# A change to a kernel

A Trainium2 kernel in raw Bass. Each change is traced through the code before it is run; then its result is given, and at the end why.

## The inputs

From the reference program:

~~~python
D_MODEL = 1024
BATCH = 1
SEQ = 2048
DEPTH = 1
DEC_BATCH = 8
DEC_SEQ = 4
PAST_LEN = 2048
PAGE_SIZE = 128
W_GROUP = D_MODEL // 4
D_MIX = 4 * W_GROUP
N_HEADS = 4
HEAD_DIM = W_GROUP // N_HEADS
N_IN_COLS = 9 * W_GROUP
CONV_A = 4
CONV_B = 3
RGLRU_C = 8.0
POOL_WINDOWS = (2, 4, 8, 16)
POOL_BUF = max(POOL_WINDOWS) - 1
POOL_GROUP = W_GROUP // len(POOL_WINDOWS)
D_FF = 4 * D_MODEL
Q_BLOCK = 128
SB_BIAS_INIT = -7.0
ALPHA = (2.0 * DEPTH) ** 0.25
BETA = (8.0 * DEPTH) ** -0.25
LN_EPS = 1e-5
kernel_name = "hybrid_parallel_heads_decode_step"
~~~

The reference program's inputs, by name, type and shape:

~~~text
x_prompt: float32 [1, 2048, 1024]
x_sample: float32 [8, 4, 1024]
cache_k: float32 [1, 160, 128, 4, 64]
cache_v: float32 [1, 160, 128, 4, 64]
state_rglru_h: float32 [1, 8, 256]
state_conv_a: float32 [1, 8, 3, 256]
state_conv_b: float32 [1, 8, 2, 256]
state_pool: float32 [1, 8, 15, 256]
page_table: int32 [8, 16]
ln_in_g: float32 [1024]
ln_in_b: float32 [1024]
w_in: float32 [1, 1024, 2304]
conv_a_w: float32 [1, 4, 256]
conv_a_b: float32 [1, 256]
lru_wa: float32 [1, 4, 64, 64]
lru_ba: float32 [1, 256]
lru_wx: float32 [1, 4, 64, 64]
lru_bx: float32 [1, 256]
lru_lambda: float32 [1, 256]
conv_b_w: float32 [1, 3, 256]
sb_bias: float32 [1, 4]
pool_w: float32 [1, 4, 64, 64]
pool_scale: float32 [1, 256]
w_out: float32 [1, 1024, 1024]
ln1_g: float32 [1, 1024]
ln1_b: float32 [1, 1024]
w_ff1: float32 [1, 1024, 4096]
w_ff2: float32 [1, 4096, 1024]
ln2_g: float32 [1, 1024]
ln2_b: float32 [1, 1024]
~~~

## The kernel

This version passes the check below. Parts that the changes do not touch are left out, as marked.

~~~python
from contextlib import ExitStack, contextmanager
import numpy as np
import concourse.bass as bass
from concourse import mybir
F32 = mybir.dt.float32
F32R = mybir.dt.float32r
I32 = mybir.dt.int32
ACT = mybir.ActivationFunctionType
ALU = mybir.AluOpType
P = 128
D = 1024
KT = D // P
SEQ = 2048
DECB, DECT = 8, 4
SMP = DECB * DECT
TOK = SEQ + SMP
BLK = 416
NB = TOK // BLK
ROW = 104
# ... lines 20 to 35 left out
HD = 64
NH = 4
PAGE = 128
NPG = 16
PAST = NPG * PAGE
RING = 4
# ... lines 42 to 44 left out
CHW = 512
# ... lines 46 to 48 left out
BUFA, BUFB, BUFP = 3, 2, 15
# ... lines 50 to 55 left out
PCW, PCB, PBA, PBX, PLAM, PBW, PSC, PINV, NPV = 0, 4, 5, 6, 7, 8, 11, 12, 13
# ... lines 57 to 101 left out
SETS = [(c, h, a) for c in range(CH) for h in range(NH) for a in range(c, -1, -1)]
N_SETS, N_UNITS = len(SETS), 4 * len(SETS)
FIRST = [SETS.index((c, h, c)) for c in range(CH) for h in range(NH)]
FINAL = [SETS.index((c, h, 0)) for c in range(CH) for h in range(NH)]
# ... lines 106 to 109 left out
for _b, _n in enumerate(SHARE):
# ... lines 111 to 118 left out
P_AT = {pb: j for j, pb in enumerate(P_STEPS)}
STG = 4
STORES = [16 * len(range(u, N_P, STG)) for u in range(STG)]
PORD = [(XA, 0), (GA, 0), (XA, 1), (GA, 1), (XB, 0), (GC, 0), (GB, 0), (XP, 0), (XB, 1), (GC, 1), (GB, 1), (XP, 1)] + [
    (g, c) for g in (K, V, Q) for c in (0, 1)]
# ... lines 124 to 130 stand in the diff
LASTW = SEQ - (NB - 1) * BLK
SUNITS = 2 * 4 * DECB
K_AT, V_AT = 10, 33
# ... lines 134 to 143 left out
def build(nc, x_all, w_all, pvec, lnp, rows2, gates_a, gates_x, poolw, sbh, sbr, masks, ident_d, ck, cv, ptab,
          st_h, st_a, st_b, st_p, y_out, kv_out, so_out):
    ctx = ExitStack()
    with ctx:
        def sb(name, shape, dt=F32, stack=ctx):
            return stack.enter_context(nc.sbuf_tensor(name, shape, dt))
# ... lines 150 to 154 left out
        PS = ctx.enter_context(nc.psum_tensor("PS", [P, 8, 512], F32))
# ... lines 156 to 159 left out
        pv = sb("pv", [P, 2, NPV])
        ln_gb = sb("ln_gb", [P, 4, KT])
        mask = sb("mask", [P, DECT + 32])
        hs = sb("hs", [P, 2, DECB])
        bias_h = sb("bias_h", [P, NH + 1])
        nbias_h = sb("nbias_h", [P, NH + 1])
# ... lines 166 to 169 left out
        rstd = sb("rstd", [P, 4])
        nmr = sb("nmr", [P, 4])
# ... lines 172 to 179 stand in the diff
        with ExitStack() as e1:
            xha = sb("x_hi", [P, NB - 1, KT, BLK], F32R, e1)
            xla = sb("x_lo", [P, NB - 1, KT, BLK], F32R, e1)
            stage = sb("stage", [P, STG, BLK], F32, e1)
            with ExitStack() as e:
# ... lines 185 to 189 left out
                    rows_a = sb("rows_a", [P, NR, D], F32, f)
                    xf = sb("x_full", [P, 4, BLK], F32, f)
# ... lines 192 to 198 stand in the diff
                    at = sb("a_t", [P, BLK], F32, f)
                    ah_ = sb("a_state", [P, 2, BLK], F32, f)
# ... lines 201 to 203 left out
                    bu = sb("b_u", [P, LASTW + BUFB + DECB * (BUFB + DECT)], F32, f)
                    bo = sb("b_out", [P, BLK], F32, f)
                    dx = sb("d_x", [P, 2, LASTW + BUFP + DECB * (BUFP + DECT)], F32, f)
                    d1 = sb("d_sum_a", [P, LASTW + BUFP + DECB * (BUFP + DECT)], F32, f)
                    d2 = sb("d_sum_b", [P, LASTW + BUFP + DECB * (BUFP + DECT)], F32, f)
                    d5 = sb("d_mean", [P, BLK], F32, f)
# ... lines 210 to 215 stand in the diff
            return xla[:, b, :, :] if b < NB - 1 else xlb[:, :, :]
        def x_rows(b):
# ... lines 218 to 222 left out
        with ExitStack() as e:
# ... lines 224 to 228 left out
            hl = sb("h_lo", [P, KT, BLK], F32R, e)
            acc = sb("mlp_sum", [P, KT, BLK], F32, e)
# ... lines 231 to 236 stand in the diff
                pg = sb("pages", [P, RING, 4 * 2 * P], F32, e3)
            with ExitStack() as e3:
                yin = sb("y_block", [P, KT, BLK], F32, e3)
                sb("behind_y", [P, NR * D - KT * BLK], F32, e3)
                with ExitStack() as e4:
                    kst = sb("k_rows", [P, CHW], F32, e4)
                    khl = sb("k_hi_lo", [P, 2, 2, CHW], F32R, e4)
                    vst = sb("v_rows", [HD, CHW], F32, e4)
                    vhl = sb("v_hi_lo", [P, 4, P], F32R, e4)
                    qst = sb("q_rows", [P, CHW], F32, e4)
# ... lines 247 to 251 left out
                    ytm = sb("y_low_part", [HD, CHW], F32, e4)
                    ych = sb("y_head", [HD, CHW], F32, e4)
                with ExitStack() as e4:
                    ghl = sb("pages_hi_lo", [P, 2, 2, 4 * 2 * P], F32R, e4)
                    sS = sb("s_sample", [P, PAST + SMP], F32, e4)
                    kqs = sb("qkv_sample", [P, 6, SMP], F32, e4)
# ... lines 258 to 262 left out
                    with ExitStack() as e5:
                        nS = sb("n_sample", [P, PAST + SMP + 1], F32, e5)
                        qw = sb("q_windows", [P, 2368], F32R, e5)
                        zS = sb("z_sample", [P, CHW], F32, e5)
                        zlow = sb("z_low_part", [P, CHW], F32, e5)
                    with ExitStack() as e5:
                        wsp = sb("wT_sample", [P, NPG, DECB, 32], F32R, e5)
# ... lines 270 to 284 left out
        s_act, s_dve, s_pool = sem("act_own"), sem("dve_own"), sem("pool_own")
# ... lines 286 to 290 left out
        s_axc, s_agp, s_agev, s_aact, s_amade = sem("a_conv_made"), sem("a_gates_done"), sem("a_gates_evacuated"), sem("a_act_done"), sem("ya_made")
        s_bmade = sem("yb_made")
        s_dmean, s_dgp, s_dev = sem("d_mean_made"), sem("d_product_done"), sem("yd_made")
# ... lines 294 to 297 left out
        s_pt = sem("page_table_in")
# ... lines 299 to 301 left out
        s_pg = [sem(f"pages_in{n}") for n in range(RING)]
# ... lines 303 to 324 left out
        def wait_apart(eng, sem, value):
            eng.wait_ge(sem, value)
            eng.nop(nofuse=True)
# ... lines 328 to 330 left out
            def up(self, ins):
                ins.then_inc(self.sem, 1)
                self.n += 1
            def sync(self):
                wait_apart(self.eng, self.sem, self.base + self.n)
            def op(self, ins):
                self.up(ins)
                self.sync()
# ... lines 339 to 348 left out
        def _(sp):
# ... lines 350 to 357 left out
            def load_rows(b):
                if b >= 2:
                    sp.wait_ge(s_bt, (b - 1) * KT)
                for j in range(NR):
                    at = b * BLK + j * ROW
                    sp.dma_start(x_rows(b)[0:ROW, j, :], x_all[at:at + ROW]).then_inc(s_xin[b % 2], 16)
# ... lines 364 to 381 left out
            const(pv[:, :, :], pvec)
            const(mask[:, :], masks)
            const(bias_h[:, 0:NH], sbh)
            const(bias_h[:, NH:NH + 1], sbr)
# ... lines 386 to 403 left out
            for c in range(2):
                for n, src in enumerate((gates_a, gates_x, poolw)):
                    for h in range(2):
                        const(gsel[HD * h:HD * h + HD, c, n, HD * h:HD * h + HD], src[2 * c + h])
            assert n_const[0] == CONST_ALL
            for j in range((NB - 1) * GRP, N_P):
                p, b = P_STEPS[j]
                store_stage(j)
                if b == NB - 1 and p < 2:
# ... lines 413 to 419 stand in the diff
                sp.wait_ge(m, 16 * NB * 2)
            def load_weights(n):
                sp.wait_ge(s_wl, n + (NC_IN - 1))
                sp.dma_start(raw[:, n % 2, :], w_all[tile_at(n)]).then_inc(s_raw[n % 2], 16)
            load_weights(2)
            load_weights(3)
# ... lines 426 to 431 stand in the diff
                if w:
                    sp.wait_ge(s_qlo, w)
                for half in range(2):
                    sp.dma_start(qst[HD * half:HD * half + HD, :], rows).then_inc(s_qin, 16)
            def load_k(v):
                c, h, a = SETS[v]
                rows = kv_out[h // 2, HD * (h % 2):HD * (h % 2) + HD, a * CHW:(a + 1) * CHW]
                if v:
                    sp.wait_ge(s_klo, v)
                for half in range(2):
                    sp.dma_start(kst[HD * half:HD * half + HD, :], rows).then_inc(s_kin2, 16)
            def load_v(v):
# ... lines 444 to 446 left out
                sp.dma_start(vst[:, :], kv_out[2 + h // 2, HD * (h % 2):HD * (h % 2) + HD, a * CHW:(a + 1) * CHW]).then_inc(s_vin2, 16)
            def attention(tau):
# ... lines 449 to 454 left out
                if tau % 4 == 3 and (tau - 7) // 4 in FINAL:
                    w = FINAL.index((tau - 7) // 4)
                    c, h = divmod(w, NH)
                    sp.wait_ge(s_yc, w + 1)
                    sp.dma_start(y_d[4 + h // 2, HD * (h % 2):HD * (h % 2) + HD, c * CHW:(c + 1) * CHW], ych[:, :]).then_inc(s_yc_st, 16)
            def cols(b):
                return slice(b * BLK, (b + 1) * BLK)
# ... lines 462 to 483 left out
            def sample_inputs():
                sp.wait_ge(s_yc_st, 16 * CH * NH)
                sp.wait_ge(s_pt, 16)
                for c in range(2):
                    for n, src in enumerate((proj_d[AT[Q, c]], kv_out[c], kv_out[2 + c])):
                        sp.dma_start(kqs[:, 2 * n + c, :], src[:, SEQ:TOK]).then_inc(s_kqs, 16)
            def sample_pages(u):
# ... lines 491 to 496 left out
                ids = [sp.value_load(ptb[0:1, b * NPG + c * 4 + g:b * NPG + c * 4 + g + 1], min_val=0, max_val=cv.shape[0] - 1)
                       for g in range(4)]
                if u >= RING:
                    sp.wait_ge(s_ktr if u - RING < 32 else s_glo, u - RING + 1)
                for g, page in enumerate(ids):
                    sp.dma_start(pg[:, u % RING, g * 2 * P:(g + 1) * 2 * P], src[bass.ds(page, 1)].rearrange("o p n -> p (o n)")).then_inc(
                        s_pg[u % RING], 16)
# ... lines 504 to 515 left out
            for n in range(N_STEPS):
# ... lines 517 to 532 left out
                if b == 3:
                    if r == 0:
                        sample_inputs()
                    if r == 9:
# ... lines 537 to 543 stand in the diff
                        for c in range(2):
                            sp.dma_start(y_d[4 + c, :, SEQ:TOK], ycs[:, c, :]).then_inc(s_yst, 16)
            for j in range(NR):
# ... lines 547 to 549 left out
        def _(pe):
# ... lines 551 to 581 left out
                    project(b * GRP + p)
            def a_gates(n):
                pe.wait_ge(s_axc, n + 1)
# ... lines 585 to 591 stand in the diff
                    pe.wait_ge(s_dev, n)
                pe.matmul(PS[:, 5, 0:BLK], gsel[:, n // NB, 2, :], d5[:, :], start=True, stop=True).then_inc(s_dgp, 1)
            pe.wait_ge(s_const, CONST_ALL)
# ... lines 595 to 602 stand in the diff
            pe.wait_ge(s_dev, 2 * NB)
            pe.wait_ge(s_sel, 1)
            def scores(t):
# ... lines 606 to 613 left out
                q = qs[:, (c * NH + h) % 2, i * P:(i + 1) * P]
# ... lines 615 to 627 left out
            def turn_v(v):
# ... lines 629 to 631 left out
                for j in range(4):
                    ins = pe.transpose(PS[:, 4, j * HD:(j + 1) * HD], vst[:, j * P:(j + 1) * P], ident[0:HD, 0:HD])
# ... lines 634 to 660 left out
            def sample_new():
# ... lines 662 to 667 left out
                pe.wait_ge(s_yc, CH * NH)
# ... lines 669 to 675 left out
            def sample_turn(u):
                pe.wait_ge(s_pg[u % RING], 64 * (u // RING + 1))
# ... lines 678 to 731 left out
            def sample(r):
                if r == K_AT - 1:
                    sample_new()
                for u in range(2 * (r - 1 - K_AT), 2 * (r - K_AT)):
                    if 0 <= u < 32:
                        sample_scores(u)
                for u in range(2 * (r - K_AT), 2 * (r - K_AT) + 2):
                    if 0 <= u < 32:
                        sample_turn(u)
                if 0 <= r - (K_AT + 19) < 4:
                    sample_w_turn(r - (K_AT + 19))
                for m in range(2 * (r - 1 - V_AT), 2 * (r - V_AT)):
                    if 0 <= m < 32:
                        sample_values(m)
                if r - V_AT >= 3 and (r - V_AT - 3) % 2 == 0 and (r - V_AT - 3) // 2 < DECB:
                    sample_pairs((r - V_AT - 3) // 2)
# ... lines 748 to 838 left out
        def _(act):
# ... lines 840 to 845 left out
            def norm(src, dst, j, col):
                act.activation(dst, src, ACT.Identity, bias=nmr[0:ROW, col:col + 1], scale=rstd[0:ROW, col:col + 1]).then_inc(s_nat, 1)
# ... lines 848 to 854 left out
            def block_back(b, ks):
                for k in ks:
                    if k % 2 == 0:
# ... lines 858 to 862 left out
                        act.activation(xf[:, k % 4, :], PS[:, 4 + k % 4, 0:BLK], ACT.Identity, bias=ln_gb[:, 1, k:k + 1],
# ... lines 864 to 897 left out
            def a_act(n):
                c, b = divmod(n, NB)
# ... lines 900 to 910 stand in the diff
                act.activation(ag[:, n % 2, :], ag[:, n % 2, :], ACT.Gelu_apprx_tanh).then_inc(s_aact, 1)
            def d_act(n):
                act.wait_ge(s_dgp, n + 1)
                if n:
                    act.wait_ge(s_mst[2], 16 * n)
                act.activation(d6[:, :], PS[:, 5, 0:BLK], ACT.Copy, bias=0.0, scale=pv[:, n // NB, PSC:PSC + 1]).then_inc(s_dev, 1)
            for j in range((NB - 1) * GRP, N_P):
# ... lines 918 to 927 left out
                    split_hi(p + 4)
                if b == NB - 1 and p >= GRP:
# ... lines 930 to 937 stand in the diff
                    act.wait_ge(s_z, 4 * FIRST[w - 1])
                act.activation(qs[:, w % 2, :], qst[:, :], ACT.Copy).then_inc(s_qhi, 1)
# ... lines 940 to 944 left out
            def round_v(v):
# ... lines 946 to 948 left out
                act.activation(vhl[:, :, 0:HD], PS[:, 4, 0:4 * HD].rearrange("p (j d) -> p j d", d=HD), ACT.Copy).then_inc(s_vhi, 1)
            def sigmoids(t):
# ... lines 951 to 955 left out
                act.activation(sP[:, t % 3, 0:w], PS[:, 6, 0:w], ACT.Sigmoid, scale=HD ** -0.5, bias=bias_h[:, h:h + 1])
# ... lines 957 to 959 left out
                act.activation(nP[:, t % 6, 0:w], PS[:, 6, 0:w], ACT.Sigmoid, scale=-HD ** -0.5, bias=nbias_h[:, h:h + 1]).then_inc(s_sn, 1)
# ... lines 961 to 968 left out
            def low_part(w):
# ... lines 970 to 972 left out
                act.activation(ytm[:, :], PS[HD:P, 3, :], ACT.Copy).then_inc(s_ylow, 1)
# ... lines 974 to 1042 left out
            def z_low(e):
# ... lines 1044 to 1049 left out
                half = e % 2
                w = SMP if e < 2 else CHW
                at_ = half * SMP if e < 2 else 0
                act.activation(zlow[HD * half:HD * half + HD, 0:w], PS[HD - HD * half:P - HD * half, 3, at_:at_ + w], ACT.Copy).then_inc(s_zlow, 1)
            def sample_sigmoids(c):
# ... lines 1055 to 1058 left out
                act.activation(nS[:, cols], zS[:, 0:w], ACT.Sigmoid, bias=nbias_h[:, NH:NH + 1], scale=-HD ** -0.5).then_inc(s_sns, 1)
            def pages_hi(u):
# ... lines 1061 to 1063 left out
                else:
                    act.wait_ge(s_pg[u % RING], 64 * (u // RING + 1))
# ... lines 1066 to 1081 left out
            def sample(r):
                if r == K_AT - 1:
                    act.wait_ge(s_vnt, 1)
                    act.activation(vnw[:, 0, :], PS[0:SMP, 4, 0:2 * P], ACT.Copy).then_inc(s_vnh, 1)
                    z_low(0)
                    z_low(1)
                if r == K_AT:
                    sample_sigmoids(-1)
                for u in range(2 * (r - K_AT), 2 * (r - K_AT) + 2):
                    if 0 <= u < 32:
                        pages_hi(u)
                if r - K_AT >= 2 and (r - K_AT - 2) % 2 == 0 and (r - K_AT - 2) // 2 < 8:
                    z_low(2 + (r - K_AT - 2) // 2)
                if r - K_AT >= 5 and (r - K_AT - 5) % 4 == 0 and (r - K_AT - 5) // 4 < 4:
                    sample_sigmoids((r - K_AT - 5) // 4)
                if 0 <= r - (K_AT + 19) < 4:
                    sample_w_hi(r - (K_AT + 19))
                for m in range(2 * (r - V_AT), 2 * (r - V_AT) + 2):
                    if 0 <= m < 32:
                        pages_hi(32 + m)
                if r - V_AT >= 2 and (r - V_AT - 2) % 2 == 0 and (r - V_AT - 2) // 2 < DECB:
                    sample_rows((r - V_AT - 2) // 2)
# ... lines 1104 to 1109 left out
            for n in range(N_STEPS + 1):
                b, r = divmod(n - KT, STEPS_B)
                if 0 <= b < NB - 1 and r == 56:
# ... lines 1113 to 1124 stand in the diff
                    norm1_back(0, range(KT))
                if b >= 0 and n < N_STEPS:
                    if b < NB - 1 and r == 55:
# ... lines 1128 to 1140 left out
        def _(dve):
            own = Tally(dve, s_dve)
            def split_lo(p):
                dve.wait_ge(s_wh, p + 1)
                dve.tensor_tensor(wp_lo(p), raw[:, p % 2, :], wp_hi(p).bitcast(F32), ALU.subtract).then_inc(s_wl, 1)
# ... lines 1146 to 1161 left out
            def block_nmr(b):
# ... lines 1163 to 1167 left out
                dve.scalar_tensor_tensor(out=nmr[0:ROW, :], in0=mv[0:ROW, :, 0], scalar=-1.0, in1=rstd[0:ROW, :], op0=ALU.mult,
                                         op1=ALU.mult).then_inc(s_nmr, 1)
            def block_back(b, ks):
                for k in ks:
                    if k % 2:
# ... lines 1173 to 1177 left out
                        dve.tensor_scalar(xf[:, k % 4, :], PS[:, 4 + k % 4, 0:BLK], ln_gb[:, 0, k:k + 1], ln_gb[:, 1, k:k + 1],
                                          ALU.mult, ALU.add).then_inc(s_xfd, 1)
                        for d in (k - 1, k):
                            dve.wait_ge(s_xh, b * KT + d + 1)
                            dve.tensor_tensor(x_lo(b)[:, d, :], xf[:, d % 4, :], x_hi(b)[:, d, :].bitcast(F32), ALU.subtract).then_inc(s_xl, 1)
            dve.memset(gsel[:, :, :, :], 0.0).then_inc(s_mzero, 1)
            dve.wait_ge(s_tri, 1)
            dve.tensor_copy(above[:, :], tri[:, :])
# ... lines 1186 to 1189 left out
            split_lo(0)
            split_lo(1)
            block_var(1)
            for b in range(NB):
# ... lines 1194 to 1197 left out
                if b == 0:
                    split_lo(2)
                    split_lo(3)
                if b + 2 < NB:
                    block_var(b + 2)
# ... lines 1203 to 1208 stand in the diff
            op(dve.tensor_scalar(nbias_h[:, :], bias_h[:, :], -1.0, None, ALU.mult))
            for b in range(DECB):
                ins = dve.tensor_copy(bmask[:, b, :], mask[:, 0:DECT])
            ins.then_inc(s_bm, 1)
            L = lambda n: lam[:, :, n]
            lamv = pv[:, :, PLAM]
            op(dve.tensor_scalar(L(4), lamv, -1.0, None, ALU.mult))
# ... lines 1216 to 1224 left out
            op(dve.tensor_tensor(L(5), L(5), L(3), ALU.mult))
            op(dve.tensor_tensor(L(5), L(5), L(6), ALU.add))
            op(dve.tensor_tensor(L(5), L(5), L(1), ALU.mult))
            op(dve.scalar_tensor_tensor(out=L(5), in0=L(4), scalar=0.0, in1=L(5), op0=ALU.max, op1=ALU.add))
            dve.tensor_scalar(L(7), L(5), RC / 2, None, ALU.mult).then_inc(s_lam, 1)
            def parts(b):
                return LASTW if b == NB - 1 else BLK
            def conv(dst, src, b, c, col, taps, halo, bias):
                n0 = parts(b)
                for j in range(taps):
                    pairs = [(dst[:, 0:n0], src[:, j:j + n0])]
                    if b == NB - 1:
                        pairs.append((dst[:, n0:BLK].rearrange("p (b t) -> p b t", b=DECB),
                                      ext_at(src, halo)[:, :, j:j + DECT]))
                    for d_, s_ in pairs:
                        if j == 0:
                            own.up(dve.tensor_scalar(d_, s_, pv[:, c, col:col + 1], bias, ALU.mult, ALU.add))
                        else:
                            own.up(dve.scalar_tensor_tensor(out=d_, in0=s_, scalar=pv[:, c, col + j:col + j + 1], in1=d_,
                                                            op0=ALU.mult, op1=ALU.add))
                    own.sync()
            def collect(c, at, src, halo):
                own.up(dve.tensor_copy(so[:, c, at:at + halo], src[:, LASTW:LASTW + halo]))
                own.up(dve.tensor_copy(so[:, c, at + halo:at + halo * (1 + DECB)].rearrange("p (b t) -> p b t", b=DECB),
                                       ext_at(src, halo)[:, :, DECT:]))
            def a_conv(n):
                c, b = divmod(n, NB)
                x = ax[:, n % 2, :]
# ... lines 1253 to 1261 stand in the diff
            def a_rest(n):
                c, b = divmod(n, NB)
                n0 = parts(b)
                h = ah_[:, n % 2, :]
                dve.wait_ge(s_aact, n + 1)
                if n:
# ... lines 1268 to 1274 stand in the diff
                first = ah_[:, (n + 1) % 2, BLK - 1:BLK] if b else 0.0
                own.up(dve.tensor_tensor_scan(h[:, 0:n0], ar[:, 0:n0], aq[:, 0:n0], first, ALU.mult, ALU.add))
                if b == NB - 1:
                    dve.wait_ge(s_hin, 32)
                    for d in range(DECB):
                        ts = slice(n0 + d * DECT, n0 + (d + 1) * DECT)
                        own.up(dve.tensor_tensor_scan(h[:, ts], ar[:, ts], aq[:, ts], hs[:, c, d:d + 1], ALU.mult, ALU.add))
                own.sync()
                if b == NB - 1:
                    own.up(dve.tensor_copy(so[:, c, SO_H:SO_H + 1], h[:, n0 - 1:n0]))
                    own.up(dve.tensor_copy(so[:, c, SO_H + 1:SO_H + 1 + DECB],
                                           h[:, n0:BLK].rearrange("p (b t) -> p b t", b=DECB)[:, :, DECT - 1]))
                dve.tensor_tensor(at[:, :], h[:, :], ag[:, n % 2, :], ALU.mult).then_inc(s_amade, 1)
            def b_mix(n):
# ... lines 1289 to 1294 left out
                own.up(dve.tensor_tensor(bu[:, first:BUFB + n0], bx[:, first:BUFB + n0], bc[:, first:BUFB + n0], ALU.mult))
                if b == NB - 1:
                    new = lambda t: t[:, BUFB + n0:BUFB + BLK].rearrange("p (b t) -> p b t", b=DECB)
                    own.up(dve.tensor_tensor(ext_at(bu, BUFB)[:, :, BUFB:], new(bx), new(bc), ALU.mult))
# ... lines 1299 to 1303 left out
                conv(bo, bu, b, c, PBW, 3, BUFB, 0.0)
                dve.tensor_tensor(bo[:, :], bo[:, :], bg[:, :], ALU.mult).then_inc(s_bmade, 1)
            def d_mix(n):
# ... lines 1307 to 1314 left out
                def wider(dst, src, half, rows):
                    a = 2 * half - 1
                    own.up(dve.tensor_tensor(dst[rows, a:BUFP + n0], src[rows, a:BUFP + n0],
                                             src[rows, a - half:BUFP + n0 - half], ALU.add))
                    if b == NB - 1:
                        d_, s_ = ext_at(dst, BUFP)[rows], ext_at(src, BUFP)[rows]
                        own.up(dve.tensor_tensor(d_[:, :, a:], s_[:, :, a:], s_[:, :, a - half:BUFP + DECT - half], ALU.add))
                    own.sync()
                every, low, high = slice(0, P), slice(0, HD), slice(HD, P)
# ... lines 1324 to 1332 left out
                for rows, t in ((low, d1), (high, d2)):
                    own.up(dve.scalar_tensor_tensor(out=d5[rows, 0:n0], in0=t[rows, BUFP:BUFP + n0], scalar=pv[rows, c, PINV:PINV + 1],
                                                    in1=x[rows, BUFP:BUFP + n0], op0=ALU.mult, op1=ALU.subtract))
                    if b == NB - 1:
                        own.up(dve.scalar_tensor_tensor(out=d5[rows, n0:BLK].rearrange("p (b t) -> p b t", b=DECB),
                                                        in0=ext_at(t, BUFP)[rows][:, :, BUFP:], scalar=pv[rows, c, PINV:PINV + 1],
                                                        in1=ext_at(x, BUFP)[rows][:, :, BUFP:], op0=ALU.mult, op1=ALU.subtract))
                own.sync()
                if b == 0:
                    for rows, t in ((low, d1), (high, d2)):
                        own.up(dve.tensor_tensor(d5[rows, 0:16], t[rows, BUFP:BUFP + 16], mask[rows, DECT + 16 * c:DECT + 16 * c + 16],
                                                 ALU.mult))
# ... lines 1345 to 1360 stand in the diff
                    d_mix(D_AT[j])
            split_lo(NC_IN + 1)
            dve.sem_inc(s_sodone, 1)
            def round_q(w):
                dve.wait_ge(s_qhi, w + 1)
                dve.tensor_tensor(qs[HD:P, w % 2, :], qst[HD:P, :], qs[HD:P, w % 2, :].bitcast(F32), ALU.subtract).then_inc(s_qlo, 1)
            def round_k(v):
                dve.wait_ge(s_khi, v + 1)
                dve.tensor_tensor(khl[:, v % 2, 1, :], kst[:, :], khl[:, v % 2, 0, :].bitcast(F32), ALU.subtract).then_inc(s_klo, 1)
            def round_v(v):
                dve.wait_ge(s_vhi, v + 1)
                dve.tensor_tensor(vhl[:, :, HD:P], PS[:, 4, 0:4 * HD].rearrange("p (j d) -> p j d", d=HD), vhl[:, :, 0:HD].bitcast(F32),
                                  ALU.subtract).then_inc(s_vlo, 1)
            def scan(t):
# ... lines 1375 to 1378 left out
                dve.tensor_tensor_scan(rev(n_t[:, 0:w]), rev(n_t[:, 0:w]), rev(n_t[:, 0:w]), n_t[:, w:w + 1], ALU.mult,
                                       ALU.bypass).then_inc(s_scan2, 1)
            def mult(t):
                v, i, w, top = unit(t)
                dve.wait_ge(s_scan2, t + 1)
                dve.tensor_tensor(sP[:, t % 3, 0:w], sP[:, t % 3, 0:w], nP[:, t % 6, 1:w + 1], ALU.mult).then_inc(s_w, 1)
            def round_w(t):
# ... lines 1386 to 1388 left out
                dve.tensor_tensor(wtl[:, 0:nj, i * P:(i + 1) * P], PS[:, 5 + 2 * (t % 2), 0:w].rearrange("p (j q) -> p j q", q=P),
                                  wth[:, 0:nj, i * P:(i + 1) * P].bitcast(F32), ALU.subtract).then_inc(s_wtl, 1)
            def head(w):
# ... lines 1392 to 1394 left out
                dve.tensor_tensor(ych[:, :], ytm[:, :], PS[0:HD, 3, :], ALU.add).then_inc(s_yc, 1)
            def attention(tau):
                if 1 <= tau < N_UNITS + 1:
                    mult(tau - 1)
# ... lines 1399 to 1408 left out
            def lo_ahead(n):
# ... lines 1410 to 1412 left out
                dve.tensor_tensor(w_lo(n), raw[:, n % 2, :], w_hi(n).bitcast(F32), ALU.subtract).then_inc(s_wl, 1)
# ... lines 1414 to 1429 left out
            def hidden_lo(n):
# ... lines 1431 to 1433 left out
                dve.tensor_tensor(hl[:, i, :], hf[:, f % 2, :], hh[:, i, :].bitcast(F32), ALU.subtract).then_inc(s_hl, 1)
            def split_y(b, g):
                k = KORD[2 * g]
                dve.wait_ge(s_yh, b * 4 + g + 1)
                dve.tensor_tensor(al[:, k:k + 2, :], yin[:, k:k + 2, :], ah[:, k:k + 2, :].bitcast(F32), ALU.subtract).then_inc(s_yl, 1)
# ... lines 1439 to 1451 left out
            def norm1_rows(b, js):
# ... lines 1453 to 1455 left out
                for j in js:
                    row_rstd(e + j)
                    dve.scalar_tensor_tensor(out=nmr[0:ROW, j:j + 1], in0=mv[0:ROW, j, 0:1], scalar=-1.0,
                                             in1=rstd[0:ROW, j:j + 1], op0=ALU.mult, op1=ALU.mult).then_inc(s_nmr, 1)
            def norm1_back(b, ks):
                for k in ks:
                    if k % 2:
                        dve.wait_ge(s_bt, (NB + b) * KT + k + 1)
                        dve.tensor_scalar(xr[:, k, :], PS[:, 4 + k % 4, 0:BLK], ln_gb[:, 2, k:k + 1], ln_gb[:, 3, k:k + 1],
                                          ALU.mult, ALU.add).then_inc(s_xfd, 1)
                for k in ks:
                    dve.wait_ge(s_xh, (NB + b) * KT + k + 1)
                    dve.tensor_tensor(al[:, k, :], xr[:, k, :], ah[:, k, :].bitcast(F32), ALU.subtract).then_inc(s_xl, 1)
            def norm2_row(b, j):
# ... lines 1470 to 1476 left out
                op(dve.scalar_tensor_tensor(out=row, in0=PS[0:ROW, bank:bank + 2, :].rearrange("p a b -> p (a b)"),
                                            scalar=mv[0:ROW, j, 0:1], in1=gb2[0:ROW, 0, :], op0=ALU.subtract, op1=ALU.mult))
                dve.scalar_tensor_tensor(out=row, in0=row, scalar=rstd[0:ROW, j:j + 1], in1=gb2[0:ROW, 1, :], op0=ALU.mult,
                                         op1=ALU.add).then_inc(s_row, 1)
# ... lines 1481 to 1494 stand in the diff
                dve.tensor_tensor(knw[:, 1, :, :], kqs[:, 2:4, :], knw[:, 0, :, :].bitcast(F32), ALU.subtract).then_inc(s_kn, 1)
                own.up(dve.tensor_tensor(sel[:, :], ident[0:32, 0:16], ident[0:32, 16:32], ALU.add))
            def v_new_lo():
                dve.wait_ge(s_vnh, 1)
                dve.tensor_tensor(vnw[:, 1, :], PS[0:SMP, 4, 0:2 * P], vnw[:, 0, :].bitcast(F32), ALU.subtract).then_inc(s_vnl, 1)
            def z_add(e):
                half = e % 2
                rows = slice(HD * half, HD * half + HD)
                w = SMP if e < 2 else CHW
                at_ = half * SMP if e < 2 else 0
                dve.wait_ge(s_zlow, e + 1)
                if e >= 2 and half == 0:
                    dve.wait_ge(s_sns, e // 2)
                dve.tensor_tensor(zS[rows, 0:w], zlow[rows, 0:w], PS[rows, 3, at_:at_ + w], ALU.add).then_inc(s_zadd, 1)
            def pages_lo(u):
                dve.wait_ge(s_ghi, u + 1)
                src = PS[:, 4 + 2 * (u % 2):6 + 2 * (u % 2), :].rearrange("p a b -> p (a b)") if u < 32 else pg[:, u % RING, :]
                dve.tensor_tensor(ghl[:, u % 2, 1, :], src, ghl[:, u % 2, 0, :].bitcast(F32), ALU.subtract).then_inc(s_glo, 1)
            def sample_scan(k):
                dve.wait_ge(s_sns, 5)
                first, last = (3 - k) * CHW, (4 - k) * CHW if k else PAST + SMP
                if k == 0:
                    new = slice(PAST, PAST + SMP)
# ... lines 1518 to 1520 left out
                    own.up(dve.tensor_tensor(sS[:, new], sS[:, new], bm, ALU.mult))
                    op(dve.scalar_tensor_tensor(out=nS[:, new], in0=nS[:, new], scalar=-1.0, in1=bm, op0=ALU.add, op1=ALU.mult))
                    op(dve.tensor_scalar(nS[:, new], nS[:, new], 1.0, None, ALU.add))
                piece = nS[:, first:last]
                op(dve.tensor_tensor_scan(rev(piece), rev(piece), rev(piece), nS[:, last:last + 1], ALU.mult, ALU.bypass))
                dve.tensor_tensor(sS[:, first:last], sS[:, first:last], nS[:, first + 1:last + 1], ALU.mult).then_inc(s_ws, 1)
            def sample_w_lo(k):
                dve.wait_ge(s_wsh, k + 1)
                if k == 0:
                    own.up(dve.tensor_tensor(wnw[:, :, 16:32], PS[0:SMP, 5, 0:P].rearrange("p (b r) -> p b r", r=16),
                                             wnw[:, :, 0:16].bitcast(F32), ALU.subtract))
                t = 4 * (3 - k)
                dve.tensor_tensor(wsp[:, t:t + 4, :, 16:32], PS[:, 4 + 2 * (k % 2), :].rearrange("p (j b r) -> p j b r", b=DECB, r=16),
                                  wsp[:, t:t + 4, :, 0:16].bitcast(F32), ALU.subtract).then_inc(s_wsl, 1)
            def sample_result():
                dve.wait_ge(s_ysel, DECB)
                for h in range(NH):
                    rows = slice(HD * (h % 2), HD * (h % 2) + HD)
                    src = PS[rows, 5, 64 * (h // 2):64 * (h // 2) + DECB * 8].rearrange("p (b s) -> p b s", s=8)
# ... lines 1540 to 1546 stand in the diff
                    z_add(0)
                    z_add(1)
                for u in range(2 * (r - K_AT), 2 * (r - K_AT) + 2):
                    if 0 <= u < 32:
                        pages_lo(u)
                if r - K_AT >= 2 and (r - K_AT - 2) % 2 == 0 and (r - K_AT - 2) // 2 < 8:
                    z_add(2 + (r - K_AT - 2) // 2)
                if 0 <= r - (K_AT + 18) < 4:
                    sample_scan(r - (K_AT + 18))
                if 0 <= r - (K_AT + 19) < 4:
                    sample_w_lo(r - (K_AT + 19))
                for m in range(2 * (r - V_AT), 2 * (r - V_AT) + 2):
                    if 0 <= m < 32:
                        pages_lo(32 + m)
                if r == V_AT + 18:
                    sample_result()
# ... lines 1563 to 1570 left out
            for n in range(N_STEPS + 1):
# ... lines 1572 to 1575 left out
                if n and step_at(n - 1)[0] != "up":
                    result(n - 1)
                if 1 <= tau < N_UNITS + 1:
# ... lines 1579 to 1590 stand in the diff
                    norm1_back(0, range(KT))
                if b >= 0 and n < N_STEPS:
                    if b < NB - 1 and r == 55:
# ... lines 1594 to 1606 left out
        def _(pool):
            own = Tally(pool, s_pool)
            own.op(pool.memset(tri[:, :], 0.0))
            pool.affine_select(out=tri[:, :], in_=tri[:, :], compare_op=ALU.is_gt, fill=FAR, base=0, pattern=[[-1, P]],
# ... lines 1611 to 1613 left out
            pool.affine_select(out=rows16, in_=rows16, compare_op=ALU.is_ge, fill=0.0, base=0, pattern=[[-16, DECB], [0, DECT]],
                               channel_multiplier=1).then_inc(s_bm, 1)
            pool.wait_ge(s_bm, 2)
            pool.affine_select(out=rows16, in_=rows16, compare_op=ALU.is_ge, fill=0.0, base=15, pattern=[[16, DECB], [0, DECT]],
# ... lines 1618 to 1627 left out
            def span(b, halo):
                return slice(b * BLK - (halo if b else 0), min((b + 1) * BLK, SEQ))
# ... lines 1630 to 1632 left out
            def a_load(n):
                c, b = divmod(n, NB)
                x = ax[:, n % 2, :]
                if n >= 2:
                    pool.wait_ge(s_amade, n - 1)
                stored(XA, c, b)
                stored(GA, c, b)
                with_halo(x, XA, c, b, BUFA, s_ain[n % 2])
                pool.dma_start(ag[:, n % 2, :], proj_d[AT[GA, c], :, b * BLK:(b + 1) * BLK]).then_inc(s_ain[n % 2], 16)
                if b == NB - 1:
                    pool.dma_start(ext_at(x, BUFA)[:, :, BUFA:], new_of(proj_d[AT[XA, c]])).then_inc(s_ain[n % 2], 16)
                    pool.dma_start(ext_at(x, BUFA)[:, :, 0:BUFA], st_a[c]).then_inc(s_ain[n % 2], 16)
            def b_load(n):
# ... lines 1646 to 1648 left out
                lo = b * BLK - (BUFB if b else 0)
                for g, dst in ((XB, bx), (GC, bc)):
                    stored(g, c, b)
                    pool.dma_start(dst[:, 0 if b else BUFB:BUFB + BLK], proj_d[AT[g, c], :, lo:(b + 1) * BLK]).then_inc(s_bin, 16)
# ... lines 1653 to 1665 left out
                    pool.dma_start(ext_at(x, BUFP)[:, :, 0:BUFP], st_p[c]).then_inc(s_din[n % 2], 16)
            def put(row, n, src, made, which):
                c, b = divmod(n, NB)
# ... lines 1669 to 1680 stand in the diff
                    a_load(A_AT[j + 2])
                if j + 2 in B_AT:
                    b_load(B_AT[j + 2])
                if j + 2 in D_AT:
                    d_load(D_AT[j + 2])
# ... lines 1686 to 1697 left out
def _tiles(w, rows, cols):
    a = w.reshape(rows, KT, P, cols, P)
    return a.transpose(3, 0, 2, 1, 4).reshape(cols * rows, P, KT * P)
# ... lines 1701 to 1703 left out
def kernel(**inputs):
# ... lines 1705 to 1713 left out
    per_channel = [f["conv_a_w"][0].T, f["conv_a_b"][0][:, None], f["lru_ba"][0][:, None], f["lru_bx"][0][:, None],
                   f["lru_lambda"][0][:, None], f["conv_b_w"][0].T, f["pool_scale"][0][:, None],
                   np.repeat(np.float32(1.0) / np.array(WINDOWS, np.float32), HD)[:, None]]
# ... lines 1717 to 1748 left out
    def sample(a):
        return np.ascontiguousarray(a[SEQ:].reshape(1, DECB, DECT, NH, HD))
# ... lines 1751 to 1760 left out
~~~

## The check

Each version is built for the chip and then run in the instruction-level simulator with its race detector on. The run must end, and the outputs must be finite and agree with the reference within bounds. A version can fail by a data race, a semaphore race, a deadlock, NaN or inf, wrong values, a read of memory that it has not written, or a refusal by the build. The simulator fills memory that was never written with NaN and refuses most reads of bytes that still belong to an earlier tile.

## Change 1, to the kernel above

~~~diff
--- before.py
+++ after.py
@@ -124,7 +124,7 @@
 P_OF = {gc: p for p, gc in enumerate(PORD)}
 A_AT = {21 + 3 * n: n for n in range(2 * NB)}
 B_AT = {j: n for n, j in enumerate((37, 40, 43, 46, 49, 57, 59, 61, 63, 65))}
-D_AT = {j: n for n, j in enumerate((51, 52, 53, 54, 55, 62, 64, 66, 68, 70))}
+D_AT = {j: n for n, j in enumerate((52, 54, 56, 58, 60, 64, 66, 68, 70, 72))}
 A_IN = [16 * (2 * (n // 2 + 1) + 2 * len([m for m in range(n % 2, n + 1, 2) if m % NB == NB - 1])) for n in range(2 * NB)]
 B_IN = [16 * (3 * (n + 1) + (n + 1) // NB) for n in range(2 * NB)]
 D_IN = [16 * (n // 2 + 1 + 2 * len([m for m in range(n % 2, n + 1, 2) if m % NB == NB - 1])) for n in range(2 * NB)]
@@ -172,8 +172,6 @@
         gsel = sb("gsel", [P, 2, 3, P])
         lam = sb("lam", [P, 2, 8])
         so = sb("so", [P, 2, SO_N])
-        ptb = sb("ptb", [1, DECB * NPG], I32)
-        tri = sb("tri", [P, P])
         above = sb("above_diagonal", [P, P], F32R)
         ident_r = sb("ident_r", [P, P], F32R)
         bmask = sb("bmask", [P, DECB, DECT])
@@ -192,7 +190,7 @@
                 with ExitStack() as f:
                     ax = sb("a_x", [P, 2, LASTW + BUFA + DECB * (BUFA + DECT)], F32, f)
                     ag = sb("a_gate", [P, 2, BLK], F32, f)
-                    axc = sb("a_conv", [P, BLK], F32, f)
+                    axc = sb("a_conv", [P, 2, BLK], F32, f)
                     ar = sb("a_r", [P, BLK], F32, f)
                     ai = sb("a_i", [P, BLK], F32, f)
                     aq = sb("a_root", [P, BLK], F32, f)
@@ -210,6 +208,7 @@
                     d6 = sb("d_out", [P, BLK], F32, f)
             with ExitStack() as e:
                 rows_b = sb("rows_b", [P, NR, D], F32, e)
+                tri = sb("tri", [P, P], F32, e)
         def x_hi(b):
             return xha[:, b, :, :] if b < NB - 1 else xhb[:, :, :]
         def x_lo(b):
@@ -231,6 +230,7 @@
             xr = sb("x_residual", [P, KT, BLK], F32, e)
             hf = sb("h_full", [P, 2, BLK], F32, e)
             gb2 = sb("gb2", [P, 2, D], F32, e)
+            ptb = sb("ptb", [1, DECB * NPG], I32, e)
             with ExitStack() as e3:
                 nat3 = sb("nat3", [P, NR, D], F32, e3)
             with ExitStack() as e3:
@@ -413,7 +413,6 @@
                     load_raw(p + 6)
                 if b == NB - 1 and p >= GRP and p + 4 < NC_IN + 2:
                     load_raw(p + 4)
-            sp.dma_start(ptb[:, :], ptab).then_inc(s_pt, 16)
             for u in range(STG):
                 sp.wait_ge(s_stg[u], STORES[u])
             for m in s_t1st:
@@ -426,6 +425,7 @@
             for m in s_mst:
                 sp.wait_ge(m, 16 * 2 * NB)
             sp.wait_ge(s_so, 16)
+            sp.dma_start(ptb[:, :], ptab).then_inc(s_pt, 16)
             def load_q(w):
                 c, h = divmod(w, NH)
                 rows = proj_d[AT[Q, h // 2], HD * (h % 2):HD * (h % 2) + HD, c * CHW:(c + 1) * CHW]
@@ -537,7 +537,7 @@
                         for u in range(RING):
                             sample_pages(u)
                     for u in range(RING, SUNITS):
-                        if r == (K_AT + 1 + (u - RING) // 2 if u < 32 + RING else V_AT + 1 + (u - 36) // 2):
+                        if r == (K_AT + (u - RING) // 2 if u < 32 + RING else V_AT + (u - 36) // 2):
                             sample_pages(u)
                     if r == 51:
                         sp.wait_ge(s_yse, 4)
@@ -585,7 +585,7 @@
                 for what in (0, 1):
                     if n:
                         pe.wait_ge(s_agev, 2 * n - 1 + what)
-                    pe.matmul(PS[:, 6 + what, 0:BLK], gsel[:, n // NB, what, :], axc[:, :], start=True, stop=True).then_inc(s_agp, 1)
+                    pe.matmul(PS[:, 6 + what, 0:BLK], gsel[:, n // NB, what, :], axc[:, n % 2, :], start=True, stop=True).then_inc(s_agp, 1)
             def d_product(n):
                 pe.wait_ge(s_dmean, n + 1)
                 if n:
@@ -595,8 +595,8 @@
             for j in range(NB * GRP, N_P):
                 if j - 1 in A_AT:
                     a_gates(A_AT[j - 1])
-                if j - 1 in D_AT:
-                    d_product(D_AT[j - 1])
+                if j - 2 in D_AT:
+                    d_product(D_AT[j - 2])
                 project(j)
             pe.wait_ge(s_ev1, N_P)
             pe.wait_ge(s_agev, 4 * NB)
@@ -900,11 +900,10 @@
                 if n:
                     act.wait_ge(s_amade, n)
                 act.wait_ge(s_agp, 2 * n + 1)
-                own.up(act.activation(ar[:, :], PS[:, 6, 0:BLK], ACT.Sigmoid, bias=pv[:, c, PBA:PBA + 1]))
-                act.sem_inc(s_agev, 1)
+                act.activation(ar[:, :], PS[:, 6, 0:BLK], ACT.Sigmoid, bias=pv[:, c, PBA:PBA + 1]).then_inc(s_agev, 1)
                 act.wait_ge(s_agp, 2 * n + 2)
                 act.activation(ai[:, :], PS[:, 7, 0:BLK], ACT.Sigmoid, bias=pv[:, c, PBX:PBX + 1]).then_inc(s_agev, 1)
-                own.sync()
+                wait_apart(act, s_agev, 2 * n + 1)
                 own.op(act.activation(ar[:, :], ar[:, :], ACT.Tanh, scale=lam[:, c, 7:8]))
                 act.activation(aq[:, :], ar[:, :], ACT.Sqrt)
                 act.wait_ge(s_ain[n % 2], A_IN[n])
@@ -930,8 +929,8 @@
                     split_hi(p + 2)
                 if j in A_AT:
                     a_act(A_AT[j])
-                if j in D_AT:
-                    d_act(D_AT[j])
+                if j - 1 in D_AT:
+                    d_act(D_AT[j - 1])
             def round_q(w):
                 act.wait_ge(s_qin, 32 * (w + 1))
                 if w >= 2:
@@ -1113,12 +1112,12 @@
                     split_y(b + 1, 3)
                 if n and step_at(n - 1)[0] == "up":
                     hidden(n - 1)
+                if b == 3:
+                    sample(r)
                 hi_ahead(n + 2)
                 if n in SLOT_AT:
                     attention(SLOT_AT[n])
                 b, r = divmod(n - KT, STEPS_B)
-                if b == 3:
-                    sample(r)
                 if n == KT:
                     norm1_rows(0, (0, 1))
                     norm1_rows(0, (2, 3))
@@ -1203,6 +1202,8 @@
             def op(ins):
                 own.up(ins)
                 own.sync()
+            split_lo(4)
+            split_lo(5)
             dve.wait_ge(s_const, CONST_ALL)
             for m in s_t1st:
                 dve.wait_ge(m, 16 * NB * 2)
@@ -1253,9 +1254,9 @@
                 dve.wait_ge(s_ain[n % 2], A_IN[n])
                 if b == 0:
                     op(dve.memset(x[:, 0:BUFA], 0.0))
-                if n:
-                    dve.wait_ge(s_agp, 2 * n)
-                conv(axc, x, b, c, PCW, 4, BUFA, pv[:, c, PCB:PCB + 1])
+                if n >= 2:
+                    dve.wait_ge(s_agp, 2 * n - 2)
+                conv(axc[:, n % 2, :], x, b, c, PCW, 4, BUFA, pv[:, c, PCB:PCB + 1])
                 if b == NB - 1:
                     collect(c, SO_A, x, BUFA)
                 dve.sem_inc(s_axc, 1)
@@ -1268,7 +1269,7 @@
                     dve.wait_ge(s_mst[0], 16 * n)
                 op(dve.tensor_scalar(at[:, :], ar[:, :], 1.0, None, ALU.add))
                 op(dve.reciprocal(at[:, :], at[:, :]))
-                own.up(dve.tensor_tensor(ai[:, :], ai[:, :], axc[:, :], ALU.mult))
+                own.up(dve.tensor_tensor(ai[:, :], ai[:, :], axc[:, n % 2, :], ALU.mult))
                 own.up(dve.tensor_scalar(ar[:, :], at[:, :], 2.0, -1.0, ALU.mult, ALU.add))
                 op(dve.scalar_tensor_tensor(out=aq[:, :], in0=aq[:, :], scalar=2.0, in1=at[:, :], op0=ALU.mult, op1=ALU.mult))
                 op(dve.tensor_tensor(aq[:, :], aq[:, :], ai[:, :], ALU.mult))
@@ -1345,16 +1346,14 @@
                     own.sync()
                     op(dve.tensor_tensor(d5[:, 0:16], d5[:, 0:16], x[:, BUFP:BUFP + 16], ALU.subtract))
                 dve.sem_inc(s_dmean, 1)
-            split_lo(4)
-            split_lo(5)
             for j in range(NB * GRP + 1, N_P):
                 p, b = P_STEPS[j - 1]
+                if b == NB - 1:
+                    split_lo(p + 2)
                 if j in A_AT:
                     a_conv(A_AT[j])
-                if j - 2 in A_AT:
-                    a_rest(A_AT[j - 2])
-                if b == NB - 1:
-                    split_lo(p + 2)
+                if j - 3 in A_AT:
+                    a_rest(A_AT[j - 3])
                 if j in B_AT:
                     b_mix(B_AT[j])
                 if j in D_AT:
@@ -1481,14 +1480,20 @@
             def sample_new():
                 dve.wait_ge(s_kqs, 96)
                 op(dve.memset(qw[:, :].bitcast(F32), 0.0))
+                def window(half, h, part):
+                    rows = slice(HD * (h % 2), HD * (h % 2) + HD)
+                    a = (2 * 4 * half + h // 2) * P + h * DECT + HD * (half ^ part)
+                    return qw[rows, a:a + 4 * 272].rearrange("p (b s) -> p b s", s=272)[:, :, 0:DECT]
+                def q_rows(half, h):
+                    rows = slice(HD * (h % 2), HD * (h % 2) + HD)
+                    return kqs[rows, h // 2, 16 * half:16 * half + 16].rearrange("p (b t) -> p b t", b=4)
                 for half in range(2):
                     for h in range(NH):
-                        rows = slice(HD * (h % 2), HD * (h % 2) + HD)
-                        q = kqs[rows, h // 2, 16 * half:16 * half + 16].rearrange("p (b t) -> p b t", b=4)
-                        hi, lo = ((2 * 4 * half + h // 2) * P + h * DECT + HD * (half ^ part) for part in range(2))
-                        win = lambda a: qw[rows, a:a + 4 * 272].rearrange("p (b s) -> p b s", s=272)[:, :, 0:DECT]
-                        op(dve.tensor_copy(win(hi), q))
-                        own.up(dve.tensor_tensor(win(lo), q, win(hi).bitcast(F32), ALU.subtract))
+                        own.up(dve.tensor_copy(window(half, h, 0), q_rows(half, h)))
+                own.sync()
+                for half in range(2):
+                    for h in range(NH):
+                        own.up(dve.tensor_tensor(window(half, h, 1), q_rows(half, h), window(half, h, 0).bitcast(F32), ALU.subtract))
                 own.sync()
                 dve.sem_inc(s_qw, 1)
                 op(dve.tensor_copy(knw[:, 0, :, :], kqs[:, 2:4, :]))
@@ -1540,7 +1545,7 @@
                     src = src[:, :, DECT * (h % 2):DECT * (h % 2) + DECT]
                     dve.tensor_copy(ycs[rows, h // 2, :].rearrange("p (b t) -> p b t", b=DECB), src).then_inc(s_yse, 1)
             def sample(r):
-                if r == K_AT - 2:
+                if r == K_AT - 3:
                     sample_new()
                 if r == K_AT - 1:
                     v_new_lo()
@@ -1579,12 +1584,12 @@
                     scan(tau - 1)
                 if n and step_at(n - 1)[0] == "up":
                     hidden_lo(n - 1)
+                if b == 3:
+                    sample(r)
                 lo_ahead(n + 2)
                 if tau >= 0:
                     attention(tau)
                 b, r = divmod(n - KT, STEPS_B)
-                if b == 3:
-                    sample(r)
                 if n == KT:
                     norm1_rows(0, (0, 1))
                     norm1_rows(0, (2, 3))
@@ -1669,12 +1674,12 @@
                 pool.wait_ge(made, n + 1)
                 pool.dma_start(y_d[row + c, :, b * BLK:(b + 1) * BLK], src).then_inc(s_mst[which], 16)
             for j in range(NB * GRP, N_P):
-                if j - 3 in A_AT:
-                    put(0, A_AT[j - 3], at[:, :], s_amade, 0)
+                if j - 4 in A_AT:
+                    put(0, A_AT[j - 4], at[:, :], s_amade, 0)
                 if j - 1 in B_AT:
                     put(2, B_AT[j - 1], bo[:, :], s_bmade, 1)
-                if j - 2 in D_AT:
-                    put(6, D_AT[j - 2], d6[:, :], s_dev, 2)
+                if j - 3 in D_AT:
+                    put(6, D_AT[j - 3], d6[:, :], s_dev, 2)
                 if j == NB * GRP:
                     a_load(0)
                 if j + 2 in A_AT and A_AT[j + 2]:
~~~

### Trace

1. Hunks in order.
 - `D_AT`: `d_mix` slots become 52,54,56,58,60,64..72.
 - `ptb` and `tri` leave the permanent area.
 - `axc` gets two halves.
 - `tri` goes behind `rows_b`, and `ptb` behind `gb2`.
 - The `ptab` load moves after the `s_mst` and `s_so` waits.
 - `sample_pages` runs one r earlier.
 - The gate matmul reads `axc[:, n % 2, :]`.
 - `d_product` moves to j-2 and `d_act` to j-1.
 - `a_act` increments `s_agev` from the sigmoid and waits on it.
 - `sample(r)` moves ahead of `hi_ahead`/`lo_ahead`.
 - `split_lo(4)`, `split_lo(5)` move before the constant waits; `split_lo(p + 2)` moves first in the loop.
 - `a_conv` waits `2 * n - 2`; `a_rest` moves to j-3.
 - `sample_new` regroups its window writes and moves to r = K_AT - 3.
 - Pool stores move to j-4 and j-3.

2. `axc`. `A_AT` is 21+3n, n = 0..9. DVE iteration 24 runs `a_conv(1)`, then `a_rest(0)`. Does the early conv destroy what `a_rest(0)` multiplies? `a_conv(1)` writes half 1; `a_rest(0)` reads half 0. At n=2, half 0 is rewritten after `dve.wait_ge(s_agp, 2)`, which is both gates of n=0, and after `a_rest(0)`, whose syncs follow that read. At n=9 the wait is 16, the gates of n=7. The halves are safe.

3. The A pipeline as a cycle question.
 - `a_act(n)` waits `s_amade` n, from `a_rest(n-1)` at DVE 21+3n, just after `a_conv(n)`.
 - `a_conv(n)` needs `s_ain`, loaded by Pool at 19+3n, which waits `s_amade` n-1, from DVE iteration 18+3n.
 - `a_rest(n-1)` needs `s_aact` n, from Activation iteration 18+3n, and `s_mst[0]` 16(n-1). That comes from `put(n-2)` at Pool 19+3n, needing only `s_amade` n-1.
 - PE's `a_gates(n)` at 22+3n needs `s_axc` n+1 and the previous `s_agev`.
 
 Every dependency points backwards. The last `a_rest(9)` is at 51 and the last put at 52, inside the loop.

4. Do `ax`, `ag`, `ar` and `aq` survive the later `a_rest`? `a_load(n+2)` at Pool 25+3n waits `s_amade` n+1, after `a_rest(n)` and after `collect`'s reads, which the later DVE syncs cover. `a_act(n)` overwrites `ar` only after `s_amade` n. These reuses close.

5. `a_act`. The first sigmoid takes `s_agev` to 2n+1 and the second to 2n+2; `wait_apart(act, s_agev, 2n+1)` then guards the Tanh. Can the second increment satisfy it while `ar` is unfinished? The Trainium skill's PSUM page says ScalarE's queue is strict FIFO and engine-attached updates fire on completion. Both increments come from that engine, so reaching 2n+1 means the first sigmoid has ended. PE's wait `2n - 1 + what` uses the same counts, 1 and 2 at n=1. The removed `own.up` has no orphan, since its `own.sync` went too.

6. D pipeline. DVE `d_mix` is at D, PE's product at D+2 before `project(D+2)`, Activation at D+1, Pool's store at D+3.
 - For n=1 (54), DVE needs the product of n=0, which PE issues at 54 once `s_dmean` 1 exists.
 - `d_act(1)` at Activation 55 waits `s_mst[2]` 16, from Pool 55, which waits only `s_dev` 1.
 - `d_product(1)` at PE 56 waits `s_dev` 1, from Activation 53.
 - The last is 72: product 74, act 73, put 75.
 
 The gap at 60→64 only loosens this. `PORD` has 18 columns over NB=5, so `N_P` is plausibly 90, and no slot falls off.

7. `tri`. `rows_b` takes 4·1024·4 = 16384 bytes, then `tri` 512. What shares those bytes? The names come from omitted lines; the printed scope makes it the earlier `e`. Pool writes `tri` first; DVE waits `s_tri` and copies it to `above` before any block work it does later. Any tensor overlapping past `rows_b` has to be one written late, as with `rows_b` itself. The last block's x halves fit that description (13312 bytes each), and the low half's writes, which are DVE's, come later in DVE order. No printed line reads `tri` afterwards. The placement rests partly on lines left out.

8. `ptb`. Its load follows all `s_stg`, `s_t1st`, `s_mst` and `s_so` waits, so projections, the three mixes and the `so` store have ended and the earlier tenants are idle. Its reader `value_load` is on `sp`, after `sample_inputs` waits `s_pt` 16 at r=0; the first pages are at r=9. Written before read, with its semaphore. Space: the permanent area loses 1024 bytes, the A scope gains 1664, and the later scope gains 512. That is net +640 and -512; the totals cannot be formed.

9. `split_lo(4)` early. It waits `s_wh` 5, from `split_hi(4)` in Activation's loop at the last block. Could that need DVE's constants first? DVE has finished its five-block loop, and `gsel`'s memset is earlier still; `s_lam` serves the A path, starting at j=21. Lines 918 to 927 are left out, but no printed wait ties those projections to the delayed constants. `split_lo(p + 2)` first waits only for its high part, which Activation issues before its `a_act`.

10. `sample(r)` before `lo_ahead(n + 2)`. Are `b, r` already set on DVE? Activation prints its divmod at the loop top and a split after it. On DVE, lines 1572 to 1575 are left out; the four lines match `tau` plus that same block, so the names are plausibly set. For deadlock: pages for u are used at r = 10 + u//2 and loaded at 10 + (u-4)//2, two steps before. u=4 loads at r=10, waiting `s_ktr` 1, PE's turn of u=0 at r=10, whose page came at r=9. u=36 loads at r=33, waiting `s_glo` 33, from DVE's r=33 using page 32, loaded at r=24. u=63 is at r=46. PE's step n uses weights split at step n-2, so delayed `lo_ahead(n + 2)` does not block it. No cycle appears.

11. `sample_new`. High windows are all written, then synced, then low ones subtract them. Do windows collide? Columns are 128(h//2) + 4h + 64p + 272b; half 0 ends at 1023 and half 1 starts at 1024. Within a half 4h+16b stays below 64, so high and low differ. The largest slice end is 1152+12+64+1088 = 2316, below 2368. At r=7 it still waits `s_kqs` 96, which follows `s_yc_st`, so the attention buffers under `qw` are free. PE's `sample_new` is at r=9.

12. Forecast: no printed line yields a failure. The riskiest new access is the double-buffered `axc` with `a_conv(n+1)` ahead of `a_rest(n)`, closed by `dve.wait_ge(s_agp, 2 * n - 2)` and the `n % 2` index. The remaining doubt is space and the omitted tenants around `tri`. The version should pass.

Verdict before the run: it passes the check (chance of passing: 83 in 100).

### Result

The version passed the check. It also gave the right result on a Trainium2 chip.

## Why change 1 passed

A near version failed with a data race:

~~~text
PsumBankConflict: PSUM bank conflict (core 0): PE WRITE(PS) and the earlier Activation READ(PS) both use PSUM bank 6, partitions 0-31, and nothing orders them: the earlier instruction is Activation instruction #116 and engine PE is only synchronized with Activation instructions through #115.
Prior Instruction I-21204 : ACT Activation wait:S[a_gates_done]>=1 out=[dt.float32@a_r_set:[[416, 128], [1, 416]]] in=[dt.float32@PS_set+3072:[[4096, 128], [1, 416]], dt.float32@pv_set+5:[[26, 128], [1, 1]], 1, 0] func=ActivationFunctionType.Sigmoid  update:S[act_own]++1
[cut]
~~~

From that version to this one:

~~~diff
--- before.py
+++ after.py
@@ -901,9 +901,8 @@
                     act.wait_ge(s_amade, n)
                 act.wait_ge(s_agp, 2 * n + 1)
-                own.up(act.activation(ar[:, :], PS[:, 6, 0:BLK], ACT.Sigmoid, bias=pv[:, c, PBA:PBA + 1]))
-                act.sem_inc(s_agev, 1)
+                act.activation(ar[:, :], PS[:, 6, 0:BLK], ACT.Sigmoid, bias=pv[:, c, PBA:PBA + 1]).then_inc(s_agev, 1)
                 act.wait_ge(s_agp, 2 * n + 2)
                 act.activation(ai[:, :], PS[:, 7, 0:BLK], ACT.Sigmoid, bias=pv[:, c, PBX:PBX + 1]).then_inc(s_agev, 1)
-                own.sync()
+                wait_apart(act, s_agev, 2 * n + 1)
                 own.op(act.activation(ar[:, :], ar[:, :], ACT.Tanh, scale=lam[:, c, 7:8]))
                 act.activation(aq[:, :], ar[:, :], ACT.Sqrt)
~~~

The tightest place is PSUM bank 6. `a_gates(n)` overwrites `PS[:, 6, 0:BLK]` for the next n after waiting on `s_agev` at `2 * n - 1`, and the sigmoid of the previous n must by then have finished reading it. The kept line is `act.activation(ar[:, :], PS[:, 6, 0:BLK], ACT.Sigmoid, ...).then_inc(s_agev, 1)`: the increment belongs to the reader.

The near version put it on `act.sem_inc(s_agev, 1)` instead. The rule comes from the Trainium skill's PSUM page: a sequencer-only instruction waits only for dispatch of earlier ones, while an engine-attached update fires on completion. The message agrees: Activation #116 is the sigmoid with `wait:S[a_gates_done]>=1` (n = 0) and `update:S[act_own]++1`, and PE is ordered only through #115. The PE side is cut; it is likely the first matmul of `a_gates(1)`, which waits for `s_agev` 1.

The earlier passing kernel had the same `sem_inc`. There `a_rest(n-1)`, at j = 20+3n, waited for `s_aact` before `a_conv(n)` at 21+3n released `s_axc`, and PE waits for `s_axc`. With `a_rest` at j-3 it follows `a_conv(n)`, so that chain is gone.

The trace in hindsight. Step 5 decided it: it matched PE's `2n - 1 + what` with increments that fire on completion. It did not say that the removed `sem_inc` lacked this, nor that the moved `a_rest` took away the older protection; step 12 ranked `axc` above bank 6.

Step 3 is false in "Every dependency points backwards". `a_act(n)`, at Activation iteration 21+3n, waits for `s_agp` from `a_gates(n)` at PE iteration 22+3n.

Step 10's rule, "pages for u are used at r = 10 + u//2 and loaded at 10 + (u-4)//2", holds only for u from 2 to 31. Pages 0 to 3 load at r = 9, and pages from 32 on are used at r = 33 + (u-32)//2, so pages 32 to 35, loaded at r = 24 and 25, wait until r = 33 and 34.

Steps 6 (DVE's wait on the product, and `N_P`), 7, 8 (the space totals), 9 and 10 rested partly on left-out lines or a guess. The pass settles their open doubts about space, the tenants around `tri`, and `b, r` on DVE; the chip run also gave the right result.

To carry over. When work is reordered across engines, check each PSUM bank's next writer against the completion of its last reader: a separate `sem_inc` after a ScalarE read, with no wait for that read and no drain between them, does not show completion, and a chain through another engine may have been the only protection.
